# A change to a kernel

A Trainium2 kernel in Tile for eight cores. Each change is traced through the code before it is run; then its result is given, and at the end why.

## The inputs

From the reference program:

~~~python
D_MODEL = 1024
BATCH = 1
SEQ = 256
DEPTH = 2
GRID_W = 64
CTX_LEN = 256
NA_HEADS = 8
NA_HEAD_DIM = 64
NA_KH = 8
NA_KW = 16
NA_W = NA_HEADS * NA_HEAD_DIM
MLA_HEADS = 8
MLA_NOPE = 64
MLA_ROPE = 32
MLA_V = 64
MLA_Q_LORA = 256
MLA_KV_LORA = 128
MLA_OUT_W = MLA_HEADS * MLA_V
ROPE_THETA = 10000.0
Q_BLOCK = 128
MIX_W = NA_W + MLA_OUT_W
IN_COLS = 3 * NA_W + MLA_Q_LORA + MLA_KV_LORA + MLA_ROPE
SPLITS = [NA_W, 2 * NA_W, 3 * NA_W, 3 * NA_W + MLA_Q_LORA, 3 * NA_W + MLA_Q_LORA + MLA_KV_LORA]
POOL_WINDOWS = (2, 4, 8, 16)
POOL_GROUPS = len(POOL_WINDOWS)
POOL_GROUP = D_MODEL // POOL_GROUPS
FFN_DIM = 2816
N_EXPERTS = 8
TOP_K = 2
EXPERT_DIM = 3584
N_ATTN_LAYERS = (DEPTH + 1) // 2
N_POOL_LAYERS = DEPTH // 2
DEEPNORM_ALPHA = (2 * DEPTH) ** 0.25
DEEPNORM_BETA = (8 * DEPTH) ** -0.25
LN_EPS = 1e-5
RMS_EPS = 1e-6
kernel_name = 'hybrid_na_mla_pool_moe_trunk'
~~~

The reference program's inputs, by name, type and shape, before any split over the cores:

~~~text
x: bfloat16 [1, 256, 1024]
c: bfloat16 [1, 1024]
ctx: bfloat16 [1, 256, 1024]
c_ctx: bfloat16 [1024]
mod_w: bfloat16 [2, 1024, 6144]
mod_b: bfloat16 [2, 6144]
ln1_g: bfloat16 [2, 1024]
ln1_b: bfloat16 [2, 1024]
ln2_g: bfloat16 [2, 1024]
ln2_b: bfloat16 [2, 1024]
attn_w_in: bfloat16 [1, 1024, 1952]
na_rel_bias: bfloat16 [1, 8, 15, 31]
mla_q_norm: bfloat16 [1, 256]
mla_w_q_up: bfloat16 [1, 256, 768]
mla_kv_norm: bfloat16 [1, 128]
mla_w_kv_up: bfloat16 [1, 128, 1024]
attn_w_out: bfloat16 [1, 1024, 1024]
ffn_w_gate: bfloat16 [1, 1024, 2816]
ffn_w_up: bfloat16 [1, 1024, 2816]
ffn_w_down: bfloat16 [1, 2816, 1024]
pool_w: bfloat16 [1, 4, 256, 256]
pool_scale: bfloat16 [1, 1024]
moe_router: bfloat16 [1, 1024, 8]
moe_w_gate: bfloat16 [1, 8, 1024, 3584]
moe_w_up: bfloat16 [1, 8, 1024, 3584]
moe_w_down: bfloat16 [1, 8, 3584, 1024]
~~~

## The kernel

This version passes the check below. Parts that the changes do not touch are left out, as marked.

~~~python
import numpy as np
import ml_dtypes
import concourse.bass as bass
from concourse import mybir
F32 = mybir.dt.float32
BF = mybir.dt.bfloat16
I32 = mybir.dt.int32
U32 = mybir.dt.uint32
ACT = mybir.ActivationFunctionType
ALU = mybir.AluOpType
AX = mybir.AxisListType
ALL = ("core_a", "core_b", "hbm")
GROUPS = [list(range(8))]
ALPHA = 4 ** 0.25
BIG = -1.0e30
def input_shard_spec():
    return {
        "c": (None, ALL),
        "c_ctx": (ALL,),
        "mod_w": (None, ALL, None),
        "na_rel_bias": (None, ALL, None, None),
        "mla_w_q_up": (None, None, ALL),
# ... lines 23 to 30 left out
def _tables():
# ... lines 32 to 42 left out
    sc = np.float32(96 ** -0.5)
    tq = np.ones((128, 256), np.float32)
# ... lines 45 to 70 left out
    return tq, tk, fold, mask, cnt
def _norm_t(nc, i, ptiles, sums, pst, sb, ident, pT):
    p = ptiles[i]
    ri = sb([128, 1])
# ... lines 75 to 84 left out
def kernel(tc, ins, outs):
# ... lines 86 to 89 left out
    ident_d = nc.inline_tensor(np.eye(128).astype(bf), name="ident")
    flip_d = nc.inline_tensor(np.ascontiguousarray(np.eye(128)[::-1]).astype(bf), name="flip")
    tq_d = nc.inline_tensor(tq_np, name="tq")
# ... lines 93 to 98 left out
    io8_d = nc.inline_tensor(np.tile(np.arange(8, dtype=np.float32), (128, 1)), name="io8")
    io256_d = nc.inline_tensor(np.arange(1, 257).astype(bf).reshape(1, 256), name="io256")
    io512_d = nc.inline_tensor(np.arange(1, 513, dtype=np.float32).reshape(1, 512), name="io512")
    with (
# ... lines 103 to 106 left out
        tc.tile_pool(name="ps", bufs=8, space=bass.MemoryType.PSUM) as ps,
        tc.manual_schedule(engines={mybir.EngineType.SP, mybir.EngineType.Activation, mybir.EngineType.DVE, mybir.EngineType.PE}),
    ):
# ... lines 110 to 112 left out
        wp = early.__enter__()
        cur = [wp]
        def sb(shape, dt=F32, pool=None, name=None):
            uid[0] += 1
            return (pool or cur[0]).tile(shape, dt, name=name or f"t{uid[0]}")
        def pst(shape, dt=F32):
            return ps.tile(shape, dt, name="g")
        mm = nc.tensor.matmul
        def gather(send, pat, recv, alltoall=False, mid=None):
            with tc.collective(replica_groups=GROUPS, shared_outs=[recv], sems=1) as cc:
                (r,) = cc.sems
                kw = {"rearrange": pat} if alltoall else {"repeat": pat}
                inc = cc.remote_dma_broadcast_einops(recv, send, remote_sem=r, **kw)
                if mid is not None:
                    mid()
                cc.wait_inc(r, inc, acquire=[recv])
        def warm(n):
            if n:
                wt = pst([128, 512])
                for _ in range(n):
                    mm(wt[:], lhsT=ones[:], rhs=zer[:], start=True, stop=True)
# ... lines 134 to 138 left out
        m0 = wp.tile([128, 2048], BF, name="m0")
        ld(out=m0[:, 0:1024], in_=ins["mod_w"][0, :, 0:1024])
        ld(out=m0[:, 1024:2048], in_=ins["mod_w"][0, :, 1024:2048])
        xown = wp.tile([64, 1024], BF, name="xown")
        ld(out=xown[0:32, :], in_=ins["x"][0, bass.ds(pid * 32, 32), :])
        ld(out=xown[32:64, :], in_=ins["ctx"][0, bass.ds(pid * 32, 32), :])
        ident = cp.tile([128, 128], BF, name="ident_s")
# ... lines 146 to 149 left out
        wlat = wp.tile([128, 8, 416], BF, name="wlat")
        for h in range(2):
            ld(out=wlat[:, 4 * h:4 * h + 4, :], in_=w_in[:, 4 * h:4 * h + 4, 1536:1952])
        tkt = cp.tile([64, 64], F32, name="tkt")
        ld(out=tkt[:], in_=tk_d[bass.ds(pid, 1), :, :].rearrange("a p f -> p (a f)"))
        fold = cp.tile([64, 128], F32, name="fold_s")
# ... lines 156 to 163 left out
        wts = {}
        def then(out_, in_):
            us = 2 * int(np.prod(out_.shape)) / 330e3
            steps.append((us, out_, in_))
        def release(us, after=None):
            if after is not None:
                jk = sb([1, 1], after.dtype, pool=kp)
                ld(out=jk[:], in_=after)
            while steps and us > 0:
                c, o_, i_ = steps.pop(0)
                ld(out=o_, in_=i_)
                us -= c
        xtok = wp.tile([128, 4, 1024], BF, name="xtok")
        for t in range(2):
            then(xtok[:, t, :], ins["ctx"][0, 128 * t:128 * t + 128, :])
        for t in range(2):
            then(xtok[:, 2 + t, :], ins["x"][0, 128 * t:128 * t + 128, :])
        wna = wp.tile([128, 8, 3, 64], BF, name="wna")
        for j in range(3):
            then(wna[:, :, j, :], w_in[:, :, bass.ds(pid * 64 + 512 * j, 64)])
        wq = wp.tile([128, 2, 128], BF, name="wq")
        then(wq[:, :, 0:96], ins["mla_w_q_up"][0].rearrange("(k p) c -> p k c", p=128))
        wkv = wp.tile([128, 128], BF, name="wkv")
        then(wkv[:], ins["mla_w_kv_up"][0])
        tq = cp.tile([128, 256], F32, name="tq_s")
        then(tq[:], tq_d[:])
        namask = cp.tile([128, 2, 256], BF, name="namask_s")
        then(namask[:], mask_d[:])
        nab = wp.tile([128, 2, 256], BF, name="nab")
# ... lines 193 to 197 left out
        flip = cp.tile([128, 128], BF, name="flip_s")
        then(flip[:], flip_d[:])
        m1 = wp.tile([128, 4096], BF, name="m1")
        m2 = wp.tile([128, 6144], BF, name="m2")
# ... lines 202 to 205 left out
        wo = bp.tile([128, 1024], BF, name="wo", offset=21504)
        for j in range(2):
            then(wo[64 * j:64 * j + 64, :], ins["attn_w_out"][0, bass.ds(pid * 64 + 512 * j, 64), :])
        fg = bp.tile([128, 8, 352], BF, name="fg", offset=0)
        fu = bp.tile([128, 8, 352], BF, name="fu", offset=5632)
# ... lines 211 to 213 left out
        cnt = cp.tile([128, 128], F32, name="cnt_s")
        then(cnt[:], cnt_d[bass.ds(pid, 1), :, :].rearrange("a p f -> p (a f)"))
        fd = bp.tile([128, 3, 1024], BF, name="fd", offset=11264)
# ... lines 217 to 219 left out
        pw = bp.tile([128, 4, 2, 256], BF, name="pw", offset=17408)
        then(pw[:], ins["pool_w"][0].rearrange("g (k p) c -> p g k c", p=128))
        rw = bp.tile([128, 8, 8], BF, name="rw", offset=23552)
        then(rw[:], ins["moe_router"][0].rearrange("(k p) e -> p k e", p=128))
        tri = cp.tile([128, 128], BF, name="tri_s")
        then(tri[:], tri_d[:])
        id8 = cp.tile([8, 8], F32, name="id8_s")
        then(id8[:], id8_d[:])
        io8 = cp.tile([128, 8], F32, name="io8_s")
        then(io8[:], io8_d[:])
        io256 = cp.tile([128, 256], BF, name="io256_s")
        then(io256[:], io256_d[:].to_broadcast([128, 256]))
        io512 = cp.tile([128, 512], F32, name="io512_s")
        then(io512[:], io512_d[:].to_broadcast([128, 512]))
        lnr = cp.tile([128, 2, 128], BF, name="lnr")
# ... lines 235 to 237 left out
        def load_expert(e):
            if e > 5:
                wgu, wd = wts[e - 6]
            elif e == 5:
                wgu = bp.tile([128, 2, 8, 448], BF, name="wgu5", offset=0)
                wd = bp.tile([128, 4, 1024], BF, name="wd5", offset=14336)
            else:
                pool_e = lp if e in (3, 4) else ep
                wgu = pool_e.tile([128, 2, 8, 448], BF, name="wgu")
                wd = pool_e.tile([128, 4, 1024], BF, name="wd")
            wts[e] = (wgu, wd)
            if e < 6:
                (nc.gpsimd if e == 5 else nc.vector).memset(wd[0:64, 3, :], 0.0)
            for i, nm in enumerate(("moe_w_gate", "moe_w_up")):
                src = ins[nm][0, e].rearrange("(k p) c -> p k c", p=128)
                for hf in range(2):
                    then(wgu[:, i, 4 * hf:4 * hf + 4, :], src[:, 4 * hf:4 * hf + 4, :])
            dsrc = ins["moe_w_down"][0, e]
            for t in range(3):
                then(wd[:, t, :], dsrc[128 * t:128 * t + 128, :])
            then(wd[64:128, 3, :], dsrc[384:448, :])
        for e in range(3):
            load_expert(e)
        ones = cp.tile([128, 128], BF, name="ones")
        nc.vector.memset(ones[:], 1.0)
        onesm = cp.tile([128, 3, 128], BF, name="onesm")
        for i, n in enumerate((1024, 256, 128)):
            nc.vector.memset(onesm[:, i, :], 1.0 / n)
        zer = cp.tile([128, 512], BF, name="zer")
        nc.gpsimd.memset(zer[:], 0.0)
        onesf = cp.tile([128, 8], F32, name="onesf")
        nc.vector.memset(onesf[:], 1.0)
        eps6 = cp.tile([128, 1], F32, name="eps6")
# ... lines 271 to 281 left out
        for b in range(16):
            mm(pm[:, b, :], lhsT=m0[:, 128 * b:128 * b + 128], rhs=s4[:], start=True, stop=True)
        pmS = sb([128, 16, 2])
        nc.scalar.copy(pmS[:], pm[:, :, 2:4])
        e1 = sb([128, 32])
        nc.vector.tensor_tensor(e1[:].rearrange("p (s b) -> p b s", s=2), pm[:, :, 0:2], pmS[:], ALU.add)
        e1r = sb([128, 8, 32])
        gather(e1[:], "R p f -> S p R f", e1r[:])
        release(6.5, after=e1[0:1, 0:1])
        pxo = pst([128, 8, 64], BF)
        for k in range(8):
            nc.tensor.transpose(pxo[:, k, :], xown[:, 128 * k:128 * k + 128], ident[0:64, 0:64])
        xo = kp.tile([128, 8, 64], BF, name="xo")
        nc.vector.tensor_copy(xo[:], pxo[:])
        pt1 = pst([128, 96], BF)
        nc.tensor.transpose(pt1[:], prow1[:], ident[0:96, 0:96])
# ... lines 298 to 301 left out
        par = sb([128, 75], pool=kp)
        def lnp(i, l):
            return par[:, 16 * i + 8 * l:16 * i + 8 * l + 8]
        gqk = par[:, 72:75]
        wkr = wp.tile([128, 8, 64], BF, name="wkr")
        nc.gpsimd.tensor_copy(wkr[:, :, 0:32], wlat[:, :, 384:416])
        for g in range(2):
            for h in range(2):
                nc.gpsimd.tensor_copy(wkr[:, :, 32 + 16 * g + 8 * h:40 + 16 * g + 8 * h],
                                      wlat[:, :, 384 + 16 * g + 8 * (1 - h):392 + 16 * g + 8 * (1 - h)])
        md = sb([128, 2, 16])
        nc.vector.tensor_reduce(md[:].rearrange("p s b -> p (s b)"), e1r[:].rearrange("p r f -> p f r"), AX.X, ALU.add)
        nc.vector.tensor_tensor(md[:], md[:], mb[:, 0:16].unsqueeze(1).to_broadcast([128, 2, 16]), ALU.add)
        def bc(v, n=32):
            return v.unsqueeze(2).to_broadcast([128, 8, n])
        ho = sb([128, 8, 64])
        hhi = sb([128, 8, 64], BF)
        hlo = sb([128, 8, 64], BF)
        for s in range(2):
            sl = slice(32 * s, 32 * s + 32)
            nc.vector.tensor_tensor(ho[:, :, sl], xo[:, :, sl], bc(md[:, s, 8:16]), ALU.mult)
            nc.vector.tensor_tensor(ho[:, :, sl], ho[:, :, sl], bc(md[:, s, 0:8]), ALU.add)
            nc.scalar.copy(hhi[:, :, sl], ho[:, :, sl])
        for s in range(2):
            sl = slice(32 * s, 32 * s + 32)
            nc.vector.tensor_tensor(hlo[:, :, sl], ho[:, :, sl], hhi[:, :, sl], ALU.subtract)
        pq = [pst([128, 32])[:] for _ in range(2)]
        pkv = pst([128, 64])[:]
        pkr = pst([64, 64])[:]
        pt2 = pst([128, 76], BF)
        nc.tensor.transpose(pt2[:, 0:75], prow2[:], ident[0:75, 0:75])
        nc.vector.tensor_copy(par[:], pt2[:, 0:75])
        for i, hh in enumerate((hhi, hlo)):
# ... lines 335 to 361 left out
        nc.vector.scalar_tensor_tensor(lat[:, 64:128], pkv, gqk[:, 2:3], rs[:, 32:96], ALU.mult, ALU.mult)
        e2 = sb([128, 384], BF)
        nc.vector.tensor_copy(e2[:, 0:192], lat[:])
        nc.vector.tensor_tensor(e2[:, 192:384], lat[:], e2[:, 0:192], ALU.subtract)
        xT = wp.tile([128, 8, 512], BF, name="xT")
        for t in range(4):
            px = pst([128, 8, 128], BF)
            for k in range(8):
                nc.tensor.transpose(px[:, k, :], xtok[:, t, 128 * k:128 * k + 128], ident[:])
            if t == 1:
                nc.scalar.copy(xT[:, :, 128 * t:128 * t + 128], px[:])
            else:
                nc.vector.tensor_copy(xT[:, :, 128 * t:128 * t + 128], px[:])
        hT = wp.tile([128, 8, 512], BF, name="hT")
        lg = sb([128, 8, 384], BF)
        gather(e2[:], "R p f -> S p R f", lg[:])
        release(11.5, after=e2[0:1, 383:384])
        for s in range(2):
            for k in range(8):
                sl = slice(256 * (1 - s), 256 * (1 - s) + 256)
                if k == 6:
                    nc.gpsimd.tensor_scalar(out=hT[:, k, sl], in0=xT[:, k, sl], scalar1=md[:, s, 8 + k:9 + k],
                                            scalar2=md[:, s, k:k + 1], op0=ALU.mult, op1=ALU.add)
                elif k % 4 == 3:
                    nc.scalar.activation(hT[:, k, sl], xT[:, k, sl], ACT.Identity,
                                         scale=md[:, s, 8 + k:9 + k], bias=md[:, s, k:k + 1])
                else:
                    nc.vector.tensor_scalar(out=hT[:, k, sl], in0=xT[:, k, sl], scalar1=md[:, s, 8 + k:9 + k],
                                            scalar2=md[:, s, k:k + 1], op0=ALU.mult, op1=ALU.add)
        for g in range(2):
            for h in range(2):
                nc.gpsimd.tensor_copy(wq[:, :, 96 + 16 * g + 8 * h:104 + 16 * g + 8 * h],
                                      wq[:, :, 64 + 16 * g + 8 * (1 - h):72 + 16 * g + 8 * (1 - h)])
        pqa = pst([64, 256])
        for k in range(8):
            mm(pqa[:], lhsT=wna[:, k, 0, :], rhs=hT[:, k, 256:512], start=(k == 0), stop=(k == 7))
        pka = pst([64, 512])
        for k in range(8):
            mm(pka[:], lhsT=wna[:, k, 1, :], rhs=hT[:, k, :], start=(k == 0), stop=(k == 7))
        qa = sb([64, 256], BF)
        nc.scalar.mul(qa[:], pqa[:], 0.125)
        ka = sb([64, 512], BF)
        nc.vector.tensor_copy(ka[:], pka[:])
        pqm = pst([128, 256])
        n = 0
        for k in range(2):
            for o in (0, 192):
                mm(pqm[:].rearrange("p (r t) -> p r t", r=8), lhsT=wq[:, k, :], rhs=lg[:, :, o + 32 * k:o + 32 * k + 32],
                   start=(n == 0), stop=(n == 3))
                n += 1
        pkn = pst([64, 512])
        for i, o in enumerate((64, 256)):
            mm(pkn[:].rearrange("p (r t) -> p r t", r=8), lhsT=wkv[:, 0:64], rhs=lg[:, :, o:o + 64], start=(i == 0), stop=(i == 1))
        khi = sb([128, 512], BF)
        klo = sb([128, 512], BF)
        nc.gpsimd.tensor_copy(khi[64:128, :].rearrange("p (r t) -> p r t", r=8), lg[64:128, :, 128:192])
        nc.gpsimd.tensor_copy(klo[64:128, :].rearrange("p (r t) -> p r t", r=8), lg[64:128, :, 320:384])
        nc.scalar.copy(khi[0:64, :], pkn[:])
        qf = sb([128, 256])
        nc.vector.tensor_tensor(qf[:], pqm[:], tq[:], ALU.mult)
        qhi = sb([128, 256], BF)
        nc.vector.tensor_copy(qhi[:], qf[:])
        qlo = sb([128, 256], BF)
        nc.vector.tensor_tensor(qlo[:], qf[:], qhi[:], ALU.subtract)
        nc.vector.tensor_tensor(klo[0:64, :], pkn[:], khi[0:64, :], ALU.subtract)
        scs = [pst([128, 512]) for _ in range(4)]
        for t in range(2):
            mm(scs[t][:], lhsT=qa[:, 128 * t:128 * t + 128], rhs=ka[:], start=True, stop=False)
            mm(scs[t][:, 256:512], lhsT=flip[:], rhs=nab[:, t, :], start=False, stop=False)
            mm(scs[t][:, 256:512], lhsT=ident[:], rhs=namask[:, t, :], start=False, stop=True)
        pva = pst([128, 4, 64])
        for t in range(4):
            for k in range(8):
                mm(pva[:, t, :], lhsT=hT[:, k, 128 * t:128 * t + 128], rhs=wna[:, k, 2, :], start=(k == 0), stop=(k == 7))
        for t in range(2):
            sl = slice(128 * t, 128 * t + 128)
            mm(scs[2 + t][:], lhsT=qhi[:, sl], rhs=khi[:], start=True, stop=False)
            mm(scs[2 + t][:], lhsT=qlo[:, sl], rhs=khi[:], start=False, stop=False)
            mm(scs[2 + t][:], lhsT=qhi[:, sl], rhs=klo[:], start=False, stop=True)
        pvb = pst([128, 4, 64])
        for t in range(8):
            b = 64 * (t % 2)
            mm(pvb[b:b + 64, t // 2, :], lhsT=lg[:, t, 64:128], rhs=wkv[:, 64:128], start=True, stop=True)
        pT = sb([128, 2, 4, 256], BF)
        va = sb([128, 4, 64], BF)
        vb = sb([128, 4, 64], BF)
        pb = [sb([128, 512], BF) for _ in range(4)]
        nmx = [sb([128, 1]) for _ in range(4)]
        ssum = [sb([128, 1]) for _ in range(4)]
        po = pst([128, 256])
        oT = sb([128, 256], BF, pool=kp)
        pr = pst([128, 80, 4])
        def mod_rest(lo, hi):
            for b in range(lo, hi):
                wsrc = m1[:, 128 * b:128 * b + 128] if b < 32 else m2[:, 128 * (b - 32):128 * (b - 32) + 128]
                mm(pr[:, b, :], lhsT=wsrc, rhs=s4[:], start=True, stop=True)
        def s_max(i):
            nc.vector.tensor_reduce(nmx[i][:], scs[i][:], AX.X, ALU.max, negate=True)
        def s_exp(i):
            nc.scalar.activation(pb[i][:], scs[i][:], ACT.Exp, bias=nmx[i][:], accum_out=ssum[i][:])
        def s_norm(i):
            nc.vector.reciprocal(ssum[i][:], ssum[i][:])
            nc.vector.tensor_scalar(out=pb[i][:], in0=pb[i][:], scalar1=ssum[i][:], scalar2=None, op0=ALU.mult)
        def s_trans(i, eng):
            ptp = pst([128, 4, 128], BF)
            for kt in range(4):
                nc.tensor.transpose(ptp[:, kt, :], pb[i][:, 128 * kt:128 * kt + 128], ident[:])
            dst = pT[:, i // 2, :, 128 * (i % 2):128 * (i % 2) + 128]
            if eng == "act":
                nc.scalar.copy(dst, ptp[:])
            else:
                nc.vector.tensor_copy(dst, ptp[:])
        def s_pv(h):
            v = (va, vb)[h]
            sl = slice(64 * h, 64 * h + 64)
            for kt in range(4):
                mm(po[sl, :], lhsT=v[:, kt, :], rhs=pT[:, h, kt, :], start=(kt == 0), stop=(kt == 3))
        s_max(0)
        s_exp(0)
        s_max(1)
        s_exp(1)
        nc.scalar.copy(va[:], pva[:])
        s_norm(0)
        s_max(2)
        s_trans(0, "dve")
        mod_rest(0, 32)
        s_norm(1)
        s_exp(2)
        nc.scalar.copy(vb[:], pvb[:])
        s_max(3)
        s_trans(1, "act")
        mod_rest(32, 56)
        s_exp(3)
        s_norm(2)
        s_trans(2, "dve")
        mod_rest(56, 80)
        s_norm(3)
        prS = sb([128, 80])
        nc.scalar.copy(prS[:], pr[:, :, 2])
        e1b = sb([128, 80])
        nc.vector.tensor_tensor(e1b[:], pr[:, :, 0], prS[:], ALU.add)
        e1br = sb([128, 8, 80], pool=kp)
        gather(e1b[:], "R p f -> S p R f", e1br[:])
        release(4.0, after=e1b[0:1, 0:1])
        s_pv(0)
        s_trans(3, "act")
        nc.vector.tensor_copy(oT[0:64, :], po[0:64, :])
        s_pv(1)
        nc.vector.tensor_copy(oT[64:128, :], po[64:128, :])
        mv = sb([128, 80], pool=kp)
        def modv(l, ch):
            o = ch * 8 - 16 if l == 0 else 32 + ch * 8
            return mv[:, o:o + 8]
        def ytiles():
            return [pst([128, 2, 256]) for _ in range(4)]
        def rs_send(yps, us, gv):
            ya = [cur[0].tile([128, 8, 4, 32], BF, name=f"ysend{h}") for h in range(2)]
            yr_ = [cur[0].tile([128, 8, 128], BF, name=f"yrecv{h}") for h in range(2)]
            for b in range(4):
                src = yps[b][:].rearrange("p f (d t) -> p d f t", d=8)
                dst = ya[b // 2][:, :, 2 * (b % 2):2 * (b % 2) + 2, :]
                if b % 2:
                    for f in range(2):
                        nc.scalar.activation(dst[:, :, f, :], src[:, :, f, :], ACT.Copy, scale=gv[:, 2 * b + f:2 * b + f + 1])
                else:
                    nc.vector.tensor_tensor(dst, src, gv[:, 2 * b:2 * b + 2].unsqueeze(1).unsqueeze(3).to_broadcast([128, 8, 2, 32]), ALU.mult)
            with tc.collective(replica_groups=GROUPS, shared_outs=[yr_[0][:], yr_[1][:]], sems=1) as cc:
                (r,) = cc.sems
                inc = 0
                for h in range(2):
                    inc += cc.remote_dma_broadcast_einops(yr_[h][:], ya[h][:].rearrange("p d f t -> p d (f t)"), remote_sem=r,
                                                          rearrange="R P S F -> S P R F")
                cc.wait_inc(r, inc, acquire=[yr_[0][:], yr_[1][:]])
            release(us, after=ya[1][0:1, 0, 0, 0:1])
            return yr_
        def rs_sum(yr_, xa):
            ps_ = [pst([128, 4, 32]) for _ in range(2)]
            for h in range(2):
                for i in range(2):
                    mm(ps_[h][:], lhsT=ident[:], rhs=xa[:, 4 * h:4 * h + 4, i, :], start=(i == 0), stop=False)
            warm(4)
            for h in range(2):
                for r in range(8):
                    mm(ps_[h][:].rearrange("p f t -> p (f t)"), lhsT=ident[:], rhs=yr_[h][:, r, :], start=False, stop=(r == 7))
            return ps_
        def fuse(gain, beta, sc, sh):
            gb = sb([128, 2, 8], pool=kp)
            nc.gpsimd.tensor_tensor(gb[:, 0, :], gain, sc, ALU.mult)
            nc.gpsimd.tensor_tensor(gb[:, 1, :], beta, sc, ALU.mult)
            nc.gpsimd.tensor_tensor(gb[:, 1, :], gb[:, 1, :], sh, ALU.add)
            return gb
        def layernorm(rp, gain, beta, gb, dst, keep):
            r2 = sb([128, 8, 2, 32], BF, name="ln_r2")
            for h in range(2):
                sl = slice(4 * h, 4 * h + 4)
                nc.scalar.activation(r2[:, sl, 1, :], rp[h], ACT.Square)
            for h in range(2):
                sl = slice(4 * h, 4 * h + 4)
                nc.vector.tensor_copy(r2[:, sl, 0, :], rp[h])
            pstat = pst([128, 2, 32])
            for k in range(8):
                mm(pstat[:], lhsT=onesm[:, 0, :], rhs=r2[:, k, :, :], start=(k == 0), stop=(k == 7))
            st = sb([128, 32], name="ln_st")
            nc.scalar.activation(st[:], pstat[:, 0, :], ACT.Square)
            var = sb([128, 32], pool=kp, name="ln_var")
            nc.vector.scalar_tensor_tensor(var[:], pstat[:, 1, :], 1e-5, st[:], ALU.add, ALU.subtract)
            mean = sb([128, 32], name="ln_mean")
            nc.vector.tensor_copy(mean[:], pstat[:, 0, :])
            nc.scalar.activation(var[:], var[:], ACT.Ln)
            nc.scalar.activation(var[:], var[:], ACT.Exp, scale=-0.5)
            rstd = var[:].unsqueeze(1).to_broadcast([128, 8, 32])
            r = sb([128, 8, 32], pool=kp, name="ln_r")
            rg = sb([128, 8, 32], name="ln_rg")
            for h in range(2):
                sl = slice(4 * h, 4 * h + 4)
                nc.vector.tensor_tensor(r[:, sl, :], rp[h], mean[:].unsqueeze(1).to_broadcast([128, 4, 32]), ALU.subtract)
            nc.vector.tensor_tensor(rg[:], r[:], bc(gb[:, 0, :]), ALU.mult)
            nc.vector.tensor_tensor(rg[:], rg[:], rstd, ALU.mult)
            nc.vector.tensor_tensor(dst, rg[:], bc(gb[:, 1, :]), ALU.add)
            xn = sb([128, 8, 32], pool=kp)
            xb = sb([128, 8, 2, 32], BF, pool=kp) if keep else None
            def rest():
                tc.keep_in_program_order(nc.gpsimd.tensor_tensor(xn[:], r[:], rstd, ALU.mult))
                nc.gpsimd.tensor_tensor(xn[:], xn[:], bc(gain), ALU.mult)
                nc.gpsimd.tensor_tensor(xn[:], xn[:], bc(beta), ALU.add)
                nc.gpsimd.tensor_scalar(out=xn[:], in0=xn[:], scalar1=ALPHA, scalar2=None, op0=ALU.mult)
                if keep:
                    nc.gpsimd.tensor_copy(xb[:, :, 0, :], xn[:])
                    nc.gpsimd.tensor_tensor(xb[:, :, 1, :], xn[:], xb[:, :, 0, :], ALU.subtract)
            return xn, xb, rest
        yps = ytiles()
        for f in range(8):
            mm(yps[f // 2][:, f % 2, :], lhsT=wo[:, 128 * f:128 * f + 128], rhs=oT[:], start=True, stop=True)
        nc.vector.tensor_reduce(mv[:], e1br[:].rearrange("p r f -> p f r"), AX.X, ALU.add)
        nc.vector.tensor_tensor(mv[:], mv[:], mb[:, 16:96], ALU.add)
        xa0 = sb([128, 8, 2, 32], BF, pool=kp)
        xa0f = sb([128, 8, 32])
        nc.gpsimd.tensor_scalar(out=xa0f[:], in0=xo[:, :, 0:32], scalar1=ALPHA, scalar2=None, op0=ALU.mult)
        nc.gpsimd.tensor_copy(xa0[:, :, 0, :], xa0f[:])
        nc.gpsimd.tensor_tensor(xa0[:, :, 1, :], xa0f[:], xa0[:, :, 0, :], ALU.subtract)
        early.__exit__(None, None, None)
        late = tc.sbuf_pool(name="late", bufs=2, reuse_waits="tile")
        lp = late.__enter__()
        mid = tc.sbuf_pool(name="mid", bufs=1, reuse_waits="tile")
        cur[0] = mid.__enter__()
        for e in (3, 4):
            load_expert(e)
        yr0 = rs_send(yps, 6.0, modv(0, 2))
        gb0 = fuse(lnp(0, 0), lnp(1, 0), modv(0, 4), modv(0, 3))
        gb1 = fuse(lnp(2, 0), lnp(3, 0), modv(1, 1), modv(1, 0))
        gb2 = fuse(lnp(0, 1), lnp(1, 1), modv(1, 4), modv(1, 3))
        gps = sb([128, 8], pool=kp)
        nc.gpsimd.tensor_tensor(gps[:], modv(1, 2), par[:, 64:72], ALU.mult)
        g2o = kp.tile([128, 1], F32, name="g2o")
        nc.gpsimd.tensor_copy(g2o[:], modv(1, 5)[:, bass.ds(pid, 1)])
        g2d = kp.tile([128, 2, 128], BF, name="g2d")
        g2f = sb([128, 128])
# ... lines 619 to 621 left out
        g2row = kp.tile([128, 128], F32, name="g2row")
# ... lines 623 to 628 left out
        release(12.0, after=h1[0:1, 0, 0:1])
# ... lines 630 to 641 left out
        nc.scalar.preload_act_table_set("natural_log_exp_and_others")
        yps = ytiles()
        for f in range(8):
            for c in range(3):
                rows = 128 if c < 2 else 96
                mm(yps[f // 2][:, f % 2, :], lhsT=fd[0:rows, c, 128 * f:128 * f + 128], rhs=hid[0:rows, c, :], start=(c == 0), stop=(c == 2))
        yr1 = rs_send(yps, 6.5, modv(0, 5))
        pg2 = pst([128, 128])
        for i in range(2):
            mm(pg2[:], lhsT=ones[:], rhs=g2d[:, i, :], start=(i == 0), stop=(i == 1))
        nc.vector.tensor_copy(g2row[:], pg2[:])
        hx = sb([128, 8, 48])
        xa2, _, rest2 = layernorm([t_[:] for t_ in rs_sum(yr1, xb1)], lnp(2, 0), lnp(3, 0), gb1, hx[:, :, 8:40], False)
# ... lines 655 to 661 left out
        release(11.0, after=e6[0:1, 0, 0:1])
# ... lines 663 to 676 left out
        py = pst([128, 8, 32])
# ... lines 678 to 715 left out
        h2t = mp.tile([128, 2, 1024], BF, name="h2t", bufs=1)
        lgl = mp.tile([128, 2, 8], F32, name="lgl", bufs=1)
        ax2r = mp.tile([128, 8, 2, 32], BF, name="ax2r", bufs=1)
# ... lines 719 to 728 left out
        release(100, after=h2s[0:1, 0, 0:1])
# ... lines 730 to 748 left out
        def gate_weights():
            nc.vector.tensor_scalar(out=w12[:, :, 0:1], in0=w12[:, :, 1:2], scalar1=1.0, scalar2=None, op0=ALU.add)
            nc.vector.reciprocal(w12[:, :, 0:1], w12[:, :, 0:1])
            nc.vector.tensor_tensor(w12[:, :, 1:2], w12[:, :, 1:2], w12[:, :, 0:1], ALU.mult)
            for i in range(2):
                nc.vector.tensor_tensor(eq[:, i, :, :], eq[:, i, :, :], w12[:, :, i:i + 1].to_broadcast([128, 2, 8]), ALU.mult)
            nc.vector.tensor_tensor(gal[:], eq[:, 0, :, :], eq[:, 1, :, :], ALU.add)
        pgu = [pst([128, 2, 256]) for _ in range(4)]
        yps = [pst([128, 2, 256]) for _ in range(3)]
# ... lines 758 to 769 left out
        ysl = mp.tile([128, 8, 768], BF, name="ysl", bufs=1)
        hse = [mp.tile([128, 8, 256], BF, name=f"hse{b}", bufs=1) for b in range(2)]
        hid2 = [mp.tile([128, 4, 256], BF, name=f"hid2{b}", bufs=1) for b in range(2)]
        sil = [mp.tile([128, 256], BF, name=f"sil{b}", bufs=1) for b in range(2)]
# ... lines 774 to 776 left out
        sel = [mp.tile([128, 2, 256], BF, name=f"sel{b}", bufs=1) for b in range(2)]
        def select(e):
            eng = nc.vector
            for j in range(2):
                eng.tensor_scalar(out=sel[e % 2][:, j, :], in0=io256[:], scalar1=rks[:, 8 * j + e:8 * j + e + 1], scalar2=None, op0=ALU.is_equal)
# ... lines 782 to 794 left out
        ET = mybir.EngineType
        why = "counts of 256 tokens"
        def rload(ap, eng, lo, hi):
            return nc.values_load(ap, engines=[eng], min_val=lo, max_val=hi, skip_runtime_bounds_check_because=why)
        sil_sh = {}
        def counts(e):
            n_pe = rload(cnti[0:1, e:e + 1], ET.PE, 48, 256)
            n_act = rload(cnti[0:1, e:e + 1], ET.Activation, 48, 256)
            spe = nc.tensor.shape_register(e)
            nc.tensor.move_shape([spe], [[(1, n_pe)]])
            sac = nc.scalar.shape_register(e)
            ssl = nc.scalar.shape_register(8 + e)
            nc.scalar.move_shape([sac, ssl], [[(1, n_act), (256, 2)], [(1, n_act)]])
            sil_sh[e] = ssl
            return spe, sac
        def gather_e(e, spe, sac, bs):
            st = sel[e % 2]
            for b in bs:
                for f in range(2):
                    for j in range(2):
                        mm(pgu[b][:, f, :].shape_from_register(spe), lhsT=h2t[:, j, 256 * b + 128 * f:256 * b + 128 * f + 128],
                           rhs=st[:, j, :].shape_from_register(spe), start=(j == 0), stop=(j == 1))
                nc.scalar.activation(hse[e % 2][:, 2 * b:2 * b + 2, :].shape_from_register(sac), pgu[b][:].shape_from_register(sac), ACT.Copy)
# ... lines 818 to 836 left out
        def down(e, spe, part):
            for f in range(8):
                for c in ((0, 1, 2), (3,))[part]:
                    mm(yps[f // 2][:, f % 2, :].shape_from_register(spe), lhsT=wts[e][1][:, c, 128 * f:128 * f + 128],
                       rhs=hid2[e % 2][:, c, :].shape_from_register(spe), start=(c == 0 and f % 2 == 0), stop=(c == 3), skip_group_check=True)
        def y_out(e):
            if e == 0:
                o_d = o_a = 0
            else:
                o_d = rload(offi[0:1, e:e + 1], ET.DVE, 0, 512)
                o_a = rload(offi[0:1, e:e + 1], ET.Activation, 0, 512)
            def v(b, f, n):
                nc.vector.tensor_copy(ysl[:, f:f + n, bass.ds(o_d, 256)], yps[b][:, f % 2:f % 2 + n, :])
            def a(b, f, n):
                nc.scalar.copy(ysl[:, f:f + n, bass.ds(o_a, 256)], yps[b][:, f % 2:f % 2 + n, :])
            return [lambda: (v(0, 0, 2), a(2, 4, 2)), lambda: (v(1, 2, 1), a(3, 6, 2)), lambda: a(1, 3, 1)]
        gsl = mp.tile([128, 2, 512], BF, name="gsl", bufs=1)
        pr2 = sb([128, 2, 4])
        gs2 = mp.tile([128, 2, 512], BF, name="gs2", bufs=1)
        def combine_pos():
            nc.vector.tensor_reduce(pr2[:, :, 0:1], pos[:], AX.X, ALU.max)
            nc.vector.tensor_reduce(pr2[:, :, 1:2], pos[:], AX.X, ALU.add)
            nc.vector.tensor_tensor(pr2[:, :, 1:2], pr2[:, :, 1:2], pr2[:, :, 0:1], ALU.subtract)
            gq = sb([128, 2, 8])
            nc.vector.tensor_tensor(gq[:], pos[:], pr2[:, :, 0:1].to_broadcast([128, 2, 8]), ALU.is_equal)
            nc.vector.tensor_tensor(gq[:], gq[:], gal[:], ALU.mult)
            nc.vector.tensor_reduce(pr2[:, :, 2:3], gq[:], AX.X, ALU.add)
            nc.vector.tensor_reduce(pr2[:, :, 3:4], gal[:], AX.X, ALU.add)
            nc.vector.tensor_tensor(pr2[:, :, 3:4], pr2[:, :, 3:4], pr2[:, :, 2:3], ALU.subtract)
        def combine_half(j):
                nc.gpsimd.tensor_scalar(out=gsl[:, j, :], in0=io512[:], scalar1=pr2[:, j, 0:1], scalar2=pr2[:, j, 2:3], op0=ALU.is_equal, op1=ALU.mult)
                nc.gpsimd.tensor_scalar(out=gs2[:, j, :], in0=io512[:], scalar1=pr2[:, j, 1:2], scalar2=pr2[:, j, 3:4], op0=ALU.is_equal, op1=ALU.mult)
                nc.gpsimd.tensor_tensor(gsl[:, j, :], gsl[:, j, :], gs2[:, j, :], ALU.add)
        ysm = [None, None]
        def sum_half(h):
            ysm[h] = pst([128, 2, 128])
            for q in range(2):
                for r in range(8):
                    mm(ysm[h][:, q, :], lhsT=hse[h][:, r, 128 * q:128 * q + 128], rhs=ident[:], start=(r == 0), stop=(r == 7))
        def send_half(h):
            gather(ysl[:, :, 256 * h:256 * h + 256], "R p S x -> S p R x", hse[h][:], alltoall=True)
        ax2t = mp.tile([128, 2, 2, 128], BF, name="ax2t", bufs=1)
        def combine_t():
            for i in range(2):
                for j in range(2):
                    nc.gpsimd.tensor_copy(ax2t[:, i, j, :].rearrange("p (r q) -> p r q", r=8),
                                          ax2r[:, :, i, :].rearrange("p r (q j) -> p r j q", j=2)[:, :, j, :])
# ... lines 884 to 909 left out
        gm = mp.tile([128, 4, 256], BF, name="gm", bufs=1)
        nc.vector.tensor_copy(gm[:], pG[:])
        yT = mp.tile([128, 4, 128], BF, name="yT", bufs=1)
# ... lines 913 to 956 left out
~~~

## The check

Each version is built for the chip and then run in the instruction-level simulator with its race detector on. The run must end, and the outputs must be finite and agree with the reference within bounds. A version can fail by a data race, a semaphore race, a deadlock, NaN or inf, wrong values, a read of memory that it has not written, or a refusal by the build. The simulator fills memory that was never written with NaN and refuses most reads of bytes that still belong to an earlier tile. Tile gives a tile its slot at its first write; tiles of one tag take their slots in the order in which the code first writes them, while other ready work may be reordered; a deadlock over slots is found when the kernel is built. The race detector takes semaphore waits and drains, with what follows from them, as order. Queue order serves between TensorE's matmuls and transposes, except in the row-tile case below; on another engine it does not order a compute instruction's write after an earlier compute instruction's read, whatever the distance. It also counts as data races, when nothing orders them, two engines on one PSUM bank and 32-partition quadrant, reads included; two matmuls from different row tiles of one tiling mode into one bank and quadrant; and two Pool instructions in which different Q7 cores both read or both write the same 16 partitions, the cores being counted from each operand's start partition. A wait on an engine's compute instruction covers its earlier compute instructions. Most reads of SBUF or PSUM bytes last written under another tensor's name are refused, padding included.

## Change 1, to the kernel above

~~~diff
--- before.py
+++ after.py
@@ -173,11 +173,6 @@
                 c, o_, i_ = steps.pop(0)
                 ld(out=o_, in_=i_)
                 us -= c
-        xtok = wp.tile([128, 4, 1024], BF, name="xtok")
-        for t in range(2):
-            then(xtok[:, t, :], ins["ctx"][0, 128 * t:128 * t + 128, :])
-        for t in range(2):
-            then(xtok[:, 2 + t, :], ins["x"][0, 128 * t:128 * t + 128, :])
         wna = wp.tile([128, 8, 3, 64], BF, name="wna")
         for j in range(3):
             then(wna[:, :, j, :], w_in[:, :, bass.ds(pid * 64 + 512 * j, 64)])
@@ -246,7 +241,7 @@
                 wgu = pool_e.tile([128, 2, 8, 448], BF, name="wgu")
                 wd = pool_e.tile([128, 4, 1024], BF, name="wd")
             wts[e] = (wgu, wd)
-            if e < 6:
+            if e in (0, 1, 2, 5):
                 (nc.gpsimd if e == 5 else nc.vector).memset(wd[0:64, 3, :], 0.0)
             for i, nm in enumerate(("moe_w_gate", "moe_w_up")):
                 src = ins[nm][0, e].rearrange("(k p) c -> p k c", p=128)
@@ -287,7 +282,7 @@
         nc.vector.tensor_tensor(e1[:].rearrange("p (s b) -> p b s", s=2), pm[:, :, 0:2], pmS[:], ALU.add)
         e1r = sb([128, 8, 32])
         gather(e1[:], "R p f -> S p R f", e1r[:])
-        release(6.5, after=e1[0:1, 0:1])
+        release(4.6, after=pmS[0:1, 0, 0:1])
         pxo = pst([128, 8, 64], BF)
         for k in range(8):
             nc.tensor.transpose(pxo[:, k, :], xown[:, 128 * k:128 * k + 128], ident[0:64, 0:64])
@@ -309,6 +304,11 @@
             for h in range(2):
                 nc.gpsimd.tensor_copy(wkr[:, :, 32 + 16 * g + 8 * h:40 + 16 * g + 8 * h],
                                       wlat[:, :, 384 + 16 * g + 8 * (1 - h):392 + 16 * g + 8 * (1 - h)])
+        xa0 = sb([128, 8, 2, 32], BF, pool=kp)
+        xa0f = sb([128, 8, 32])
+        nc.gpsimd.tensor_scalar(out=xa0f[:], in0=xo[:, :, 0:32], scalar1=ALPHA, scalar2=None, op0=ALU.mult)
+        nc.gpsimd.tensor_copy(xa0[:, :, 0, :], xa0f[:])
+        nc.gpsimd.tensor_tensor(xa0[:, :, 1, :], xa0f[:], xa0[:, :, 0, :], ALU.subtract)
         md = sb([128, 2, 16])
         nc.vector.tensor_reduce(md[:].rearrange("p s b -> p (s b)"), e1r[:].rearrange("p r f -> p f r"), AX.X, ALU.add)
         nc.vector.tensor_tensor(md[:], md[:], mb[:, 0:16].unsqueeze(1).to_broadcast([128, 2, 16]), ALU.add)
@@ -325,6 +325,11 @@
         for s in range(2):
             sl = slice(32 * s, 32 * s + 32)
             nc.vector.tensor_tensor(hlo[:, :, sl], ho[:, :, sl], hhi[:, :, sl], ALU.subtract)
+        hT = wp.tile([128, 8, 512], BF, name="hT")
+        gather(hhi[:].rearrange("p k t -> p (k t)"), "R p f -> S p R f", hT[:])
+        release(2.0, after=hhi[0:1, 0, 63:64])
+        hk = hT[:].rearrange("p r (k t) -> p k r t", k=8)
+        warm(8)
         pq = [pst([128, 32])[:] for _ in range(2)]
         pkv = pst([128, 64])[:]
         pkr = pst([64, 64])[:]
@@ -363,68 +368,26 @@
         e2 = sb([128, 384], BF)
         nc.vector.tensor_copy(e2[:, 0:192], lat[:])
         nc.vector.tensor_tensor(e2[:, 192:384], lat[:], e2[:, 0:192], ALU.subtract)
-        xT = wp.tile([128, 8, 512], BF, name="xT")
-        for t in range(4):
-            px = pst([128, 8, 128], BF)
-            for k in range(8):
-                nc.tensor.transpose(px[:, k, :], xtok[:, t, 128 * k:128 * k + 128], ident[:])
-            if t == 1:
-                nc.scalar.copy(xT[:, :, 128 * t:128 * t + 128], px[:])
-            else:
-                nc.vector.tensor_copy(xT[:, :, 128 * t:128 * t + 128], px[:])
-        hT = wp.tile([128, 8, 512], BF, name="hT")
         lg = sb([128, 8, 384], BF)
         gather(e2[:], "R p f -> S p R f", lg[:])
-        release(11.5, after=e2[0:1, 383:384])
-        for s in range(2):
-            for k in range(8):
-                sl = slice(256 * (1 - s), 256 * (1 - s) + 256)
-                if k == 6:
-                    nc.gpsimd.tensor_scalar(out=hT[:, k, sl], in0=xT[:, k, sl], scalar1=md[:, s, 8 + k:9 + k],
-                                            scalar2=md[:, s, k:k + 1], op0=ALU.mult, op1=ALU.add)
-                elif k % 4 == 3:
-                    nc.scalar.activation(hT[:, k, sl], xT[:, k, sl], ACT.Identity,
-                                         scale=md[:, s, 8 + k:9 + k], bias=md[:, s, k:k + 1])
-                else:
-                    nc.vector.tensor_scalar(out=hT[:, k, sl], in0=xT[:, k, sl], scalar1=md[:, s, 8 + k:9 + k],
-                                            scalar2=md[:, s, k:k + 1], op0=ALU.mult, op1=ALU.add)
+        release(9.0, after=e2[0:1, 383:384])
         for g in range(2):
             for h in range(2):
                 nc.gpsimd.tensor_copy(wq[:, :, 96 + 16 * g + 8 * h:104 + 16 * g + 8 * h],
                                       wq[:, :, 64 + 16 * g + 8 * (1 - h):72 + 16 * g + 8 * (1 - h)])
         pqa = pst([64, 256])
         for k in range(8):
-            mm(pqa[:], lhsT=wna[:, k, 0, :], rhs=hT[:, k, 256:512], start=(k == 0), stop=(k == 7))
+            mm(pqa[:].rearrange("p (r t) -> p r t", r=8), lhsT=wna[:, k, 0, :], rhs=hk[:, k, :, 0:32], start=(k == 0), stop=(k == 7))
         pka = pst([64, 512])
-        for k in range(8):
-            mm(pka[:], lhsT=wna[:, k, 1, :], rhs=hT[:, k, :], start=(k == 0), stop=(k == 7))
+        for s in range(2):
+            for k in range(8):
+                mm(pka[:, 256 * s:256 * s + 256].rearrange("p (r t) -> p r t", r=8), lhsT=wna[:, k, 1, :],
+                   rhs=hk[:, k, :, 32 * (1 - s):32 * (1 - s) + 32], start=(k == 0), stop=(k == 7))
         qa = sb([64, 256], BF)
         nc.scalar.mul(qa[:], pqa[:], 0.125)
         ka = sb([64, 512], BF)
         nc.vector.tensor_copy(ka[:], pka[:])
-        pqm = pst([128, 256])
-        n = 0
-        for k in range(2):
-            for o in (0, 192):
-                mm(pqm[:].rearrange("p (r t) -> p r t", r=8), lhsT=wq[:, k, :], rhs=lg[:, :, o + 32 * k:o + 32 * k + 32],
-                   start=(n == 0), stop=(n == 3))
-                n += 1
-        pkn = pst([64, 512])
-        for i, o in enumerate((64, 256)):
-            mm(pkn[:].rearrange("p (r t) -> p r t", r=8), lhsT=wkv[:, 0:64], rhs=lg[:, :, o:o + 64], start=(i == 0), stop=(i == 1))
-        khi = sb([128, 512], BF)
-        klo = sb([128, 512], BF)
-        nc.gpsimd.tensor_copy(khi[64:128, :].rearrange("p (r t) -> p r t", r=8), lg[64:128, :, 128:192])
-        nc.gpsimd.tensor_copy(klo[64:128, :].rearrange("p (r t) -> p r t", r=8), lg[64:128, :, 320:384])
-        nc.scalar.copy(khi[0:64, :], pkn[:])
-        qf = sb([128, 256])
-        nc.vector.tensor_tensor(qf[:], pqm[:], tq[:], ALU.mult)
-        qhi = sb([128, 256], BF)
-        nc.vector.tensor_copy(qhi[:], qf[:])
-        qlo = sb([128, 256], BF)
-        nc.vector.tensor_tensor(qlo[:], qf[:], qhi[:], ALU.subtract)
-        nc.vector.tensor_tensor(klo[0:64, :], pkn[:], khi[0:64, :], ALU.subtract)
-        scs = [pst([128, 512]) for _ in range(4)]
+        scs = [pst([128, 512]) for _ in range(2)]
         for t in range(2):
             mm(scs[t][:], lhsT=qa[:, 128 * t:128 * t + 128], rhs=ka[:], start=True, stop=False)
             mm(scs[t][:, 256:512], lhsT=flip[:], rhs=nab[:, t, :], start=False, stop=False)
@@ -432,25 +395,14 @@
         pva = pst([128, 4, 64])
         for t in range(4):
             for k in range(8):
-                mm(pva[:, t, :], lhsT=hT[:, k, 128 * t:128 * t + 128], rhs=wna[:, k, 2, :], start=(k == 0), stop=(k == 7))
-        for t in range(2):
-            sl = slice(128 * t, 128 * t + 128)
-            mm(scs[2 + t][:], lhsT=qhi[:, sl], rhs=khi[:], start=True, stop=False)
-            mm(scs[2 + t][:], lhsT=qlo[:, sl], rhs=khi[:], start=False, stop=False)
-            mm(scs[2 + t][:], lhsT=qhi[:, sl], rhs=klo[:], start=False, stop=True)
-        pvb = pst([128, 4, 64])
-        for t in range(8):
-            b = 64 * (t % 2)
-            mm(pvb[b:b + 64, t // 2, :], lhsT=lg[:, t, 64:128], rhs=wkv[:, 64:128], start=True, stop=True)
+                mm(pva[:, t, :], lhsT=hk[:, k, 4 * (t % 2):4 * (t % 2) + 4, 32 * (1 - t // 2):32 * (1 - t // 2) + 32], rhs=wna[:, k, 2, :], start=(k == 0), stop=(k == 7))
         pT = sb([128, 2, 4, 256], BF)
         va = sb([128, 4, 64], BF)
         vb = sb([128, 4, 64], BF)
         pb = [sb([128, 512], BF) for _ in range(4)]
         nmx = [sb([128, 1]) for _ in range(4)]
         ssum = [sb([128, 1]) for _ in range(4)]
-        po = pst([128, 256])
         oT = sb([128, 256], BF, pool=kp)
-        pr = pst([128, 80, 4])
         def mod_rest(lo, hi):
             for b in range(lo, hi):
                 wsrc = m1[:, 128 * b:128 * b + 128] if b < 32 else m2[:, 128 * (b - 32):128 * (b - 32) + 128]
@@ -482,28 +434,61 @@
         s_exp(1)
         nc.scalar.copy(va[:], pva[:])
         s_norm(0)
+        pqm = pst([128, 256])
+        n = 0
+        for k in range(2):
+            for o in (0, 192):
+                mm(pqm[:].rearrange("p (r t) -> p r t", r=8), lhsT=wq[:, k, :], rhs=lg[:, :, o + 32 * k:o + 32 * k + 32],
+                   start=(n == 0), stop=(n == 3))
+                n += 1
+        pkn = pst([64, 512])
+        for i, o in enumerate((64, 256)):
+            mm(pkn[:].rearrange("p (r t) -> p r t", r=8), lhsT=wkv[:, 0:64], rhs=lg[:, :, o:o + 64], start=(i == 0), stop=(i == 1))
+        khi = sb([128, 512], BF)
+        klo = sb([128, 512], BF)
+        nc.gpsimd.tensor_copy(khi[64:128, :].rearrange("p (r t) -> p r t", r=8), lg[64:128, :, 128:192])
+        nc.gpsimd.tensor_copy(klo[64:128, :].rearrange("p (r t) -> p r t", r=8), lg[64:128, :, 320:384])
+        nc.scalar.copy(khi[0:64, :], pkn[:])
+        qf = sb([128, 256])
+        nc.vector.tensor_tensor(qf[:], pqm[:], tq[:], ALU.mult)
+        qhi = sb([128, 256], BF)
+        nc.vector.tensor_copy(qhi[:], qf[:])
+        qlo = sb([128, 256], BF)
+        nc.vector.tensor_tensor(qlo[:], qf[:], qhi[:], ALU.subtract)
+        nc.vector.tensor_tensor(klo[0:64, :], pkn[:], khi[0:64, :], ALU.subtract)
+        scs += [pst([128, 512]) for _ in range(2)]
+        for t in range(2):
+            sl = slice(128 * t, 128 * t + 128)
+            mm(scs[2 + t][:], lhsT=qhi[:, sl], rhs=khi[:], start=True, stop=False)
+            mm(scs[2 + t][:], lhsT=qlo[:, sl], rhs=khi[:], start=False, stop=False)
+            mm(scs[2 + t][:], lhsT=qhi[:, sl], rhs=klo[:], start=False, stop=True)
+        pvb = pst([128, 4, 64])
+        for t in range(8):
+            b = 64 * (t % 2)
+            mm(pvb[b:b + 64, t // 2, :], lhsT=lg[:, t, 64:128], rhs=wkv[:, 64:128], start=True, stop=True)
+        po = pst([128, 256])
+        pr = pst([128, 80, 4])
         s_max(2)
+        s_exp(2)
+        s_norm(1)
         s_trans(0, "dve")
-        mod_rest(0, 32)
-        s_norm(1)
-        s_exp(2)
-        nc.scalar.copy(vb[:], pvb[:])
         s_max(3)
         s_trans(1, "act")
-        mod_rest(32, 56)
         s_exp(3)
+        mod_rest(0, 32)
+        nc.scalar.copy(vb[:], pvb[:])
         s_norm(2)
+        s_pv(0)
         s_trans(2, "dve")
-        mod_rest(56, 80)
         s_norm(3)
+        mod_rest(32, 80)
         prS = sb([128, 80])
         nc.scalar.copy(prS[:], pr[:, :, 2])
         e1b = sb([128, 80])
         nc.vector.tensor_tensor(e1b[:], pr[:, :, 0], prS[:], ALU.add)
         e1br = sb([128, 8, 80], pool=kp)
         gather(e1b[:], "R p f -> S p R f", e1br[:])
-        release(4.0, after=e1b[0:1, 0:1])
-        s_pv(0)
+        release(5.0, after=e1b[0:1, 0:1])
         s_trans(3, "act")
         nc.vector.tensor_copy(oT[0:64, :], po[0:64, :])
         s_pv(1)
@@ -514,7 +499,7 @@
             return mv[:, o:o + 8]
         def ytiles():
             return [pst([128, 2, 256]) for _ in range(4)]
-        def rs_send(yps, us, gv):
+        def rs_send(yps, us, gv, mid=None):
             ya = [cur[0].tile([128, 8, 4, 32], BF, name=f"ysend{h}") for h in range(2)]
             yr_ = [cur[0].tile([128, 8, 128], BF, name=f"yrecv{h}") for h in range(2)]
             for b in range(4):
@@ -531,6 +516,8 @@
                 for h in range(2):
                     inc += cc.remote_dma_broadcast_einops(yr_[h][:], ya[h][:].rearrange("p d f t -> p d (f t)"), remote_sem=r,
                                                           rearrange="R P S F -> S P R F")
+                if mid is not None:
+                    mid()
                 cc.wait_inc(r, inc, acquire=[yr_[0][:], yr_[1][:]])
             release(us, after=ya[1][0:1, 0, 0, 0:1])
             return yr_
@@ -546,8 +533,8 @@
             return ps_
         def fuse(gain, beta, sc, sh):
             gb = sb([128, 2, 8], pool=kp)
-            nc.gpsimd.tensor_tensor(gb[:, 0, :], gain, sc, ALU.mult)
-            nc.gpsimd.tensor_tensor(gb[:, 1, :], beta, sc, ALU.mult)
+            tc.keep_in_program_order(nc.gpsimd.tensor_tensor(gb[:, 0, :], gain, sc, ALU.mult))
+            tc.keep_in_program_order(nc.gpsimd.tensor_tensor(gb[:, 1, :], beta, sc, ALU.mult))
             nc.gpsimd.tensor_tensor(gb[:, 1, :], gb[:, 1, :], sh, ALU.add)
             return gb
         def layernorm(rp, gain, beta, gb, dst, keep):
@@ -594,11 +581,6 @@
             mm(yps[f // 2][:, f % 2, :], lhsT=wo[:, 128 * f:128 * f + 128], rhs=oT[:], start=True, stop=True)
         nc.vector.tensor_reduce(mv[:], e1br[:].rearrange("p r f -> p f r"), AX.X, ALU.add)
         nc.vector.tensor_tensor(mv[:], mv[:], mb[:, 16:96], ALU.add)
-        xa0 = sb([128, 8, 2, 32], BF, pool=kp)
-        xa0f = sb([128, 8, 32])
-        nc.gpsimd.tensor_scalar(out=xa0f[:], in0=xo[:, :, 0:32], scalar1=ALPHA, scalar2=None, op0=ALU.mult)
-        nc.gpsimd.tensor_copy(xa0[:, :, 0, :], xa0f[:])
-        nc.gpsimd.tensor_tensor(xa0[:, :, 1, :], xa0f[:], xa0[:, :, 0, :], ALU.subtract)
         early.__exit__(None, None, None)
         late = tc.sbuf_pool(name="late", bufs=2, reuse_waits="tile")
         lp = late.__enter__()
@@ -606,10 +588,15 @@
         cur[0] = mid.__enter__()
         for e in (3, 4):
             load_expert(e)
-        yr0 = rs_send(yps, 6.0, modv(0, 2))
-        gb0 = fuse(lnp(0, 0), lnp(1, 0), modv(0, 4), modv(0, 3))
-        gb1 = fuse(lnp(2, 0), lnp(3, 0), modv(1, 1), modv(1, 0))
-        gb2 = fuse(lnp(0, 1), lnp(1, 1), modv(1, 4), modv(1, 3))
+        fused = []
+        def side():
+            fused.append(fuse(lnp(0, 0), lnp(1, 0), modv(0, 4), modv(0, 3)))
+            fused.append(fuse(lnp(2, 0), lnp(3, 0), modv(1, 1), modv(1, 0)))
+            fused.append(fuse(lnp(0, 1), lnp(1, 1), modv(1, 4), modv(1, 3)))
+        yr0 = rs_send(yps, 5.3, modv(0, 2), side)
+        for e in (3, 4):
+            nc.vector.memset(wts[e][1][0:64, 3, :], 0.0)
+        gb0, gb1, gb2 = fused
         gps = sb([128, 8], pool=kp)
         nc.gpsimd.tensor_tensor(gps[:], modv(1, 2), par[:, 64:72], ALU.mult)
         g2o = kp.tile([128, 1], F32, name="g2o")
@@ -645,7 +632,7 @@
             for c in range(3):
                 rows = 128 if c < 2 else 96
                 mm(yps[f // 2][:, f % 2, :], lhsT=fd[0:rows, c, 128 * f:128 * f + 128], rhs=hid[0:rows, c, :], start=(c == 0), stop=(c == 2))
-        yr1 = rs_send(yps, 6.5, modv(0, 5))
+        yr1 = rs_send(yps, 5.9, modv(0, 5))
         pg2 = pst([128, 128])
         for i in range(2):
             mm(pg2[:], lhsT=ones[:], rhs=g2d[:, i, :], start=(i == 0), stop=(i == 1))
~~~

### Trace

1. The diff, hunk by hunk.
   - `xtok` and its four load steps go.
   - The `memset` of `wd[0:64, 3, :]` for experts 3 and 4 leaves `load_expert`.
   - The first release becomes `release(4.6, after=pmS[0:1, 0, 0:1])`.
   - `xa0` and `xa0f` move up to just after the `wkr` copies, on Pool.
   - A gather of `hhi` into `hT`, `release(2.0)`, the view `hk` and `warm(8)` are added before `pq`.
   - `xT`, the four `px` PSUM tiles and the local `hT` computation go; `release(11.5)` becomes 9.0.
   - `pqa`, `pka` and `pva` read `hk`; the MLA block (`pqm`, `pkn`, `khi`, `klo`, `scs[2]`, `scs[3]`, `pvb`) moves after `s_norm(0)`; softmax and `mod_rest` are reordered; the next release is 5.0.
   - `rs_send` gets `mid`; `fuse` marks two Pool instructions; the `fuse` calls move into `side`; the expert 3 and 4 memsets follow `rs_send`; two budgets change to 5.3 and 5.9.

2. Does any load now come after its reader in the code? A step costs 2·elements/330e3. The removed `xtok` steps cost 4 × 0.794 = 3.18. The remaining order begins `wna` 1.19, `wq` 0.15, `wkv` 0.10, `tq` 0.20, `namask` 0.40, `nab` about 0.40 (its lines are left out), `flip` 0.10: about 2.53. Then `m1` 3.18 and `m2` 4.77 end at 10.5, `wo` at 11.3, `fg` and `fu` at 15.6, `cnt` and `fd` near 17.9.
   Cumulative budgets were 6.5, 18, 22, 28; less 3.18 that is 3.3, 14.8, 18.8, 24.8. New ones are 4.6, 6.6, 15.6, 20.6, 25.9, then 37.9, 43.8, 54.8 against 36.8, 43.3, 54.3. Each new sum exceeds the old at the same point. `wna` to `flip` are issued by 4.6; `m1`, `m2` and `wo` by 15.6, before `mod_rest` and `yps`. The loads precede their readers.

3. Do the new release markers read written bytes? `pmS` is [128,16,2], so `pmS[0:1, 0, 0:1]` is [1,1], written by `nc.scalar.copy(pmS[:], pm[:, :, 2:4])`. `hhi[0:1, 0, 63:64]` is [1,1], written by the s = 1 copy into columns 32:64. `jk` takes the source's dtype. The SP wait on `hhi` hangs on the first gather and on `xo`, whose loads were issued earlier, so no cycle arises.

4. Does `hT` hold what its readers expect? The send is [128, 512], the receive [128, 8, 512] with pattern "R p f -> S p R f", the same form as `lg`. In `hk`, partition p, chunk k, rank r, token t sits at `hT[p, r, 64k + t]`. Tokens 0:32 come from `x`, 32:64 from `ctx`, as `xown` is loaded.
   Formerly columns 0:256 of `hT` were ctx (s = 1) and 256:512 x. `pqa` takes 0:32: x. `pka` with s = 0 takes 32:64 into columns 0:256, ctx; s = 1 takes 0:32 into 256:512, x. `pva` at t = 0 takes ranks 0–3, tokens 32:64; t = 1 ranks 4–7; t = 3 ranks 4–7, tokens 0:32. Rank r owns tokens 32r to 32r+31, so the order agrees. `ho` is `xo` times scale plus shift and `hhi` its bf16 rounding, the same arithmetic as the removed code; the PE transpose of bf16 does not alter `xo`.

5. Are the operands and flags legal? The moving views are [128, 8, 32], 256 columns, with matching outputs. The stationary view for `pva` is [128, 4, 32], 128 columns with row step 512: partition from dim 0, later dims element steps, which the Trainium skill's SBUF page gives as the operand form. A builder limit on stationary dims cannot be excluded from the printed lines, but none is shown.
   `pka` holds two groups in one bank. The second group's `start` clears the bank's bits, as the PSUM page says, but the first group has already run its eighth matmul; data stays and nothing more accumulates there.

6. Does the collective collide with the next one? `hT` and `lg` each have their own `tc.collective` with its own semaphore, and `wait_inc(..., acquire=[recv])` precedes readers. `hT` has a unique name in `wp`, so no earlier tile of that tag occupies its slot; 16 KiB leave the pool with `xtok` and `xT`. `hhi` is only read afterwards.

7. Can the PSUM ring of 8 lock? First writes: `pqa`, `pka`, `scs0`, `scs1`, `pva`, `pqm`, `pkn`, `scs2` take eight. `scs3` can take the slot of `pqa`: ACT's `qa` is ahead of `s_exp(0)`. `pvb` can take the slot of `pka`: DVE's `ka` comes before `s_max(0)`. `ptp0` can use `scs0`, free after exp 0; `ptp1` `scs1` or `pva`; `pr` and `po` come after `pqm` and `pkn` are freed by `qf` and `klo`. `ptp2`, `ptp3` and four `yps` follow; at `ptp2` no more than `scs3`, `pvb`, `po` and `pr` can still be alive, and `po` and `pr` are read before `yps` is written. The `wt` of `warm(8)` has no reader and frees after its last matmul.

8. Do the in-order engines form a cycle? DVE: ka, max0, max1, norm0, qf, qhi, qlo, klo, max2, norm1, copy of `ptp0`, max3, norm2, copy of `ptp2`, norm3. ACT: qa, exp0, exp1, va, khi, exp2, copy of `ptp1`, exp3, vb. PE: scores, pva, pqm, pkn, scs2, scs3, pvb, trans0, trans1, `mod_rest(0, 32)`, `s_pv(0)`, trans2. `klo` waits on `khi`, which waits on `pkn` only. `scs2` waits on `klo`. The copy of `ptp1` waits on trans1, thus norm1, thus exp1, all ahead. `s_pv(0)` needs `va` and both head-0 copies, ahead as well. trans2 needs norm2, which needs exp2. No backward edge.
   `scs +=` extends the list that the closures hold. `po[0:64]` is read before `s_pv(1)` writes 64:128, other quadrants.

9. Are experts 3 and 4 fully written? `wts[3]` and `wts[4]` still hold their tiles after `rs_send`. Rows 0:64 of chunk 3 get the memset and 64:128 the load, disjoint partitions. Experts 0–2 cost about 8.3 each after roughly 21, so at 25.9 no expert 3 load is out yet; with two slots per tag either first writer finds a slot. All early-pool users are traced before, so the memset waits only on earlier work.

10. Does `side` block Pool? It sits between sends and `wait_inc`. It needs `mv` and `par`; `mv` is already needed for `gv` in the sends. `gb` third operation depends on the second. `fused` receives three entries before `gb0, gb1, gb2 = fused`. The Pool `xa0` operations read `xo`, written before them, and start at partition 0 on every operand, so the same cores meet; `xa0` lives in `kp` and survives.

11. Weighing: no fault emerged. The riskiest new access is the `hk` reading of `hT`, closed by `cc.wait_inc(r, inc, acquire=[recv])` and the index agreement of step 4. Residual doubt lies in the builder's view of the two-dimensional stationary operand and in the lines left out. The forecast is a pass.

Verdict before the run: it passes the check (chance of passing: 82 in 100).

### Result

The version was refused by the build.

~~~text
AssertionError: matmul: the stationary operand (lhsT) lowers to [[4096, 128], [512, 4], [1, 32]], which must be a [K, M] pattern with exactly one free dimension (got 3 dims including the partition dim); slice or rearrange lhsT so its free dims merge (the compiler back end: "RHS AP can only have one free dimension")
~~~

## Why change 1 failed

Another version passed the same check. Against the failing version:

~~~diff
--- before.py
+++ after.py
@@ -378,24 +378,25 @@
         pqa = pst([64, 256])
         for k in range(8):
             mm(pqa[:].rearrange("p (r t) -> p r t", r=8), lhsT=wna[:, k, 0, :], rhs=hk[:, k, :, 0:32], start=(k == 0), stop=(k == 7))
-        pka = pst([64, 512])
+        pka = pst([128, 512])
         for s in range(2):
             for k in range(8):
-                mm(pka[:, 256 * s:256 * s + 256].rearrange("p (r t) -> p r t", r=8), lhsT=wna[:, k, 1, :],
+                mm(pka[:, 256 * s:256 * s + 256].rearrange("p (r t) -> p r t", r=8), lhsT=wna[:, k, 1:3, :],
                    rhs=hk[:, k, :, 32 * (1 - s):32 * (1 - s) + 32], start=(k == 0), stop=(k == 7))
         qa = sb([64, 256], BF)
         nc.scalar.mul(qa[:], pqa[:], 0.125)
         ka = sb([64, 512], BF)
-        nc.vector.tensor_copy(ka[:], pka[:])
+        nc.vector.tensor_copy(ka[:], pka[0:64, :])
+        vT = sb([128, 512], BF)
+        nc.scalar.copy(vT[64:128, :], pka[64:128, :])
         scs = [pst([128, 512]) for _ in range(2)]
         for t in range(2):
             mm(scs[t][:], lhsT=qa[:, 128 * t:128 * t + 128], rhs=ka[:], start=True, stop=False)
             mm(scs[t][:, 256:512], lhsT=flip[:], rhs=nab[:, t, :], start=False, stop=False)
             mm(scs[t][:, 256:512], lhsT=ident[:], rhs=namask[:, t, :], start=False, stop=True)
-        pva = pst([128, 4, 64])
+        pva = pst([128, 4, 64], BF)
         for t in range(4):
-            for k in range(8):
-                mm(pva[:, t, :], lhsT=hk[:, k, 4 * (t % 2):4 * (t % 2) + 4, 32 * (1 - t // 2):32 * (1 - t // 2) + 32], rhs=wna[:, k, 2, :], start=(k == 0), stop=(k == 7))
+            nc.tensor.transpose(pva[:, t, :], vT[64:128, 128 * t:128 * t + 128], ident[64:128, 64:128])
         pT = sb([128, 2, 4, 256], BF)
         va = sb([128, 4, 64], BF)
         vb = sb([128, 4, 64], BF)
~~~

The build refuses the `pva` matmul added by the change: `lhsT=hk[:, k, 4 * (t % 2):4 * (t % 2) + 4, 32 * (1 - t // 2):32 * (1 - t // 2) + 32]`. `hk` is `hT[:].rearrange("p r (k t) -> p k r t", k=8)`, and `hT` is [128, 8, 512], so a partition row holds 4096 elements, ranks lie 512 apart and tokens 1 apart. Four ranks of 32 tokens give the message's `[[4096, 128], [512, 4], [1, 32]]`. Merging into one free dimension would need a rank step of 32, and it is 512. The deciding rule comes from the message: the stationary operand must be a [K, M] pattern "with exactly one free dimension". The same strided view is used as `rhs` for `pqa` and `pka`, and the other version keeps it there.

The repair removes the operand. `pka` grows to 128 rows with `lhsT=wna[:, k, 1:3, :]`, whose dims of 2 and 64 lie back to back (steps 64 and 1) and merge into one of 128. V thus comes out transposed in rows 64 to 127, `nc.scalar.copy(vT[64:128, :], pka[64:128, :])` takes it to SBUF, and four transposes from contiguous columns of `vT` fill `pva`. That cures the cause: no stationary operand lowers to two free dims any more.

On a chip. The build refuses this version, so no program exists and nothing reaches a chip.

The trace in hindsight. Step 5 went wrong. It wrote out the right shape, "The stationary view for `pva` is [128, 4, 32], 128 columns with row step 512", then passed it with the SBUF page's general operand form and "A builder limit on stationary dims cannot be excluded from the printed lines, but none is shown." That general form, later dims as element steps, was taken to cover the stationary operand without asking whether that operand has a narrower rule. Step 11 named the doubt again and still forecast a pass.

The printed code gave a hint, though not the rule: the passing kernel's `lhsT` operands, such as `hT[:, k, 128 * t:128 * t + 128]`, `wq[:, k, :]` and `wo[:, 128 * f:128 * f + 128]`, have one free run each, while multi-dim views appear as `rhs` or output.

Step 11's "riskiest new access" was therefore placed on the data of `hk`, not on its form as `lhsT`. Step 8's ACT order lists vb after exp3, which matches the new code.

To carry over. When a layout change turns a matmul's `lhsT` into a strided view, write out its [step, count] pairs and check that the free dims merge into one; a view accepted as `rhs` may still be refused as the stationary operand.
